# A change to a kernel

A Trainium2 kernel in raw Bass. Each change is traced through the code before it is run; then its result is given, and at the end why.

## The inputs

From the reference program:

~~~python
D_MODEL = 1024
BATCH = 1
SEQ = 512
DEPTH = 1
HG_WIDTH = D_MODEL // 2
HG_HEAD_DIM = 128
HG_HEADS = HG_WIDTH // HG_HEAD_DIM
ML_WIDTH = D_MODEL - HG_WIDTH
ML_V_DIM = 128
ML_HEADS = ML_WIDTH // ML_V_DIM
ML_QK_DIM = ML_V_DIM // 2
D_MIX = HG_WIDTH + ML_WIDTH
CONV_WIDTH = 4
D_FF = 2816
CHUNK = 64
EPS = 1e-6
SPLIT_SIZES = (HG_WIDTH, HG_WIDTH, HG_WIDTH, HG_WIDTH,
               ML_HEADS * ML_QK_DIM, ML_HEADS * ML_QK_DIM,
               ML_WIDTH, ML_WIDTH,
               ML_HEADS, ML_HEADS)
D_IN = 4 * HG_WIDTH + 2 * ML_HEADS * ML_QK_DIM + 2 * ML_WIDTH + 2 * ML_HEADS
DEPTH_2 = 2
MEM_LEN = 256
SGU_BLOCK = 128
A_GROUPS = 4
A_WIDTH = D_MODEL // 2
A_GROUP_DIM = A_WIDTH // A_GROUPS
POOL_WINDOWS = (2, 4, 8, 16)
B_WIDTH = D_MODEL // 2
B_GROUP_DIM = B_WIDTH // len(POOL_WINDOWS)
C_WIDTH = D_MODEL
CONV_K = 3
XATTN_HEADS = 4
XATTN_HEAD_DIM = D_MODEL // XATTN_HEADS
D_FF_2 = ((8 * D_MODEL // 3 + 127) // 128) * 128
FFN_CONV_K = 3
LN_EPS = 1e-5
def setup_inputs(seed=0):
    out = dict(first_inputs(seed))
    for name, value in second_inputs(seed + 1).items():
        if name != "x":
            out[name + "_2"] = value
    return out
def setup_inputs(seed=0):
    import zlib
    import numpy as np
    out = dict(_drawn_inputs(seed))
    spreads = {}
    factors = {'conv_b': 4.13,
     'sgu_ln_g_2': 6.784,
     'sgu_ln_b_2': 24.619,
     'sgu_b_2': 3.022,
     'ffn_conv_b_2': 8.0,
     'pool_scale_2': 3.492}
    for name, (base, spread) in spreads.items():
        noise = np.random.default_rng([zlib.crc32(name.encode()), seed]).standard_normal(out[name].shape)
        drawn = base * np.exp(spread * noise) if base else spread * noise
        out[name] = __import__('jax').numpy.asarray(drawn.astype(out[name].dtype))
    for name, factor in factors.items():
        out[name] = (out[name] * factor).astype(out[name].dtype)
    return out
~~~

## The kernel

This version passes the check below. Parts that the changes do not touch are left out, as marked.

~~~python
import concourse.bass as bass
from concourse import mybir
from contextlib import ExitStack
P = 128
T = 512
D = 1024
KD = D // P
FF = 2816
KF = FF // P
MEM = 256
NT = T // P
HEADS = 4
# ... lines 13 to 16 left out
SLOTS = 4
# ... lines 18 to 20 left out
OUTS = ["down0", "mixout", "down1", "about", "wo0", "down2", "cout", "wo1", "down3"]
U0, UNITS, IN0, USED0, _u, _in, _used = {}, {}, {}, {}, 0, 0, 0
for _name, _n in PHASES:
    U0[_name], UNITS[_name] = _u, _n
# ... lines 25 to 33 left out
TURN0 = {n: NT * i for i, n in enumerate(["start"] + OUTS)}
RMS_FIRST = {n: NT * i for i, n in enumerate(["down0", "mixout", "down1"])}
RMS_SECOND = {n: NT * i for i, n in enumerate(["start", "down0", "mixout"])}
# ... lines 37 to 46 left out
def build(nc, a):
    f32, f32r, u32 = mybir.dt.float32, mybir.dt.float32r, mybir.dt.uint32
    ACT, ALU, AX = mybir.ActivationFunctionType, mybir.AluOpType, mybir.AxisListType
    V, S, G = nc.vector, nc.scalar, nc.gpsimd
    ctx = ExitStack()
    with ctx:
        KB = 1024
# ... lines 54 to 58 left out
        a_hi = at("a_hi", [P, KD, T], f32r, 16 * KB)
        a_lo = at("a_lo", [P, KD, T], f32r, 32 * KB)
# ... lines 61 to 64 left out
        ident = at("ident", [P, P], f32, C0)
# ... lines 66 to 69 left out
        eps6, eps5, one, primed, eps24 = (small[:, n:n + 1] for n in range(5))
# ... lines 71 to 75 left out
        def arena(name, shape, dt, kb):
            return at(name, shape, dt, A0 + kb * KB)
# ... lines 78 to 123 left out
        gv = arena("gv", [P, NT, T], f32, 0)
        ug = arena("ug", [P, 4, T], f32, 8)
        PAD = 16
        pool = [arena(f"pool{n}", [P, 4, PAD + T], f32, 16 + 8.5 * n) for n in range(3)]
        ab_rows = arena("ab_rows", [P, 3, T], f32, 42)
        ws_t = arena("ws_t", [P, 4, P], f32, 48)
        pool_w = arena("pool_w", [P, 4, P], f32, 50)
        inv_cnt = arena("inv_cnt", [P, 4, PAD], f32, 52)
        bn = arena("bn", [P, NT, 6], f32, 52.5)
        mv4 = arena("mv4", [P, NT, 2], f32, 53)
        rs4 = arena("rs4", [P, NT], f32, 53.5)
# ... lines 135 to 140 stand in the diff
        k_mem = arena("k_mem", [P, KD, MEM], f32, 80)
        v_mem = arena("v_mem", [P, 2, D], f32, 0)
        q_at = arena("q_at", [P, KD, T], f32, 8)
# ... lines 144 to 149 stand in the diff
            return ctx.enter_context(nc.semaphore(name))
        w_loaded = [sem(f"w_loaded{s}") for s in range(SLOTS)]
        w_hi_done = sem("w_hi_done")
        w_split = sem("w_split")
        gemm_done = sem("gemm_done")
        out_used = sem("out_used")
        y_done = sem("y_done")
# ... lines 157 to 178 left out
        a_lo_tok = sem("a_lo_tok")
        a_hi_k = sem("a_hi_k")
        a_even = sem("a_even")
        a_odd = sem("a_odd")
# ... lines 183 to 191 left out
        dve_link = sem("dve_link")
        act_link = sem("act_link")
        SIG = {n: sem(n) for n in """gate_rows_mm c_columns_mm mlstm_m_mm mlstm_scores_mm mlstm_num_mm mlstm_den_mm cum_decay_mm
            keys_transposed rest_decay_mm state_add_mm level_scores_mm hgrn_out_mm attn_scores_mm probs_transposed
            attn_out_mm spatial_mm pool_mm mlstm_weight mlstm_square mlstm_rms gate_w_hi
            lb_sigmoid mconv_start mqk_ready f_row_log mlstm_v exp_neg_m
            mlstm_gate hgrn_input logf_ready cum_decay keys_fm rest_decay q_decay
            chunk_decay level_exp hgrn_square hgrn_rms sgu_v sgu_u sgu_std
# ... lines 200 to 206 left out
        def gemm_at(name, u, m=1):
            return 2 * (IN0[name] + u) + m + 1
# ... lines 209 to 216 left out
        def freed(name, u):
            kind, n = name.rstrip("0123"), int(name[-1]) if name[-1].isdigit() else 0
            if kind == "up":
                return ffn_banks, KF * n + u + 1
            if kind == "mixin":
                if u < 2:
                    return SIG["mconv_done"], 2 * u + 2
                if u < 4:
# ... lines 225 to 235 stand in the diff
        def hi_at(name, k=KD - 1):
            return GEN[name] + place(name, k) + 1
        def low_at(name, k):
            return (a_odd if k % 2 else a_even), GEN[name] // 2 + place(name, k) // 2 + 1
# ... lines 240 to 251 left out
        def _(sp):
# ... lines 253 to 329 left out
                sp.dma_start(a["out"][t], x[:, t, :]).then_inc(out_s, 16)
# ... lines 331 to 340 stand in the diff
                    gp.wait_ge(SIG["keys_decayed"], 1)
                elif l == 2:
# ... lines 343 to 346 left out
                mid = g[:, :, 0, hs - 1:hs].broadcast_to([P, HEADS * T // (2 * hs), hs])
                G.tensor_tensor(d[:, :, 1, :], g[:, :, 1, :], mid, ALU.subtract)
# ... lines 349 to 357 stand in the diff
            PARTS = ((w_hi, a_hi), (w_lo, a_hi), (w_hi, a_lo))
# ... lines 359 to 368 stand in the diff
                        last = mm(bank[:, b + m, cols], w[:, s, c0:c0 + P], act_in[:, k, cols],
                                  start=(k == 0 and j == 0), stop=(k == KD - 1 and j == 2))
                return last
            def feature_units(name, first, last):
                for u in range(first, last):
                    pe.wait_ge(w_split, U0[name] + u + 1)
                    bank_wait(name, u)
                    for m in range(2):
                        feature_tile(name, u, m, slice(0, T)).then_inc(gemm_done, 1)
            def head_units(name, gen):
                early, late = slice(0, T // 2), slice(T // 2, T)
# ... lines 380 to 397 left out
            def token_tile(name, u, t):
                s, b = (U0[name] + u) % SLOTS, 2 * (u % 2) + t // 2
                c0 = (t % 2) * 256
                for k in range(KD):
                    for j, (w, act_in) in enumerate(PARTS):
                        last = mm(bank[:, b, c0:c0 + 256], act_in[:, k, tok(t)], w[:, s, k * 256:k * 256 + 256],
                                  start=(k == 0 and j == 0), stop=(k == KD - 1 and j == 2))
                return last
            def token_units(name, first, last):
                for u in range(first, last):
                    pe.wait_ge(w_split, U0[name] + u + 1)
                    bank_wait(name, u)
                    for m in range(2):
                        token_tile(name, u, 2 * m)
                        token_tile(name, u, 2 * m + 1).then_inc(gemm_done, 1)
# ... lines 413 to 435 left out
            def down(name, f):
                n = UNITS[name]
                def part(u, t):
                    return rows_part(name, u, t, (h_hi, h_lo), lambda u: 2 * u, u == 0, u == n - 1)
# ... lines 440 to 449 left out
                for t in range(NT):
# ... lines 451 to 456 left out
                    if t == NT - 1:
                        last.then_inc(out_used, 1)
                    part(n - 1, t).then_inc(y_done, 1)
            def mix_out(name):
# ... lines 461 to 467 stand in the diff
                    pe.wait_ge(a_hi_k, hi_at(name, k + 1))
                    pe.wait_ge(*low_at(name, k))
                    pe.wait_ge(*low_at(name, k + 1))
# ... lines 471 to 489 left out
                for n, half in enumerate((order[:2], order[2:])):
                    for u in range(2):
# ... lines 492 to 500 left out
                        if n == 1:
                            last.then_inc(out_used, 1)
                ready(2)
                ready(3)
                for t in range(NT):
                    last = part(2, t)
# ... lines 507 to 534 stand in the diff
            def mlstm_rows():
# ... lines 536 to 667 left out
            def memory_unit(phase, u):
# ... lines 669 to 675 left out
                for m in range(2):
                    for k in range(KD):
                        for j, (w, src) in enumerate(((w_hi, mem_hi), (w_hi, mem_lo), (w_lo, mem_hi))):
# ... lines 679 to 681 left out
                            else:
                                ops = (src[:, k, m * P:(m + 1) * P], w[:, s, k * 256:k * 256 + 256])
                            last = mm(bank[:, b + m, 0:MEM], *ops,
# ... lines 685 to 722 stand in the diff
                    mm(bank[:, 4 + g, :], pool_w[:, g, :], pool[2][:, g, PAD:PAD + T],
# ... lines 724 to 731 stand in the diff
                    last.then_inc(SIG["spatial_mm"], 1)
# ... lines 733 to 766 left out
            mix_out("mixout")
# ... lines 768 to 791 stand in the diff
                if layer:
                    head_units("cin", "down2")
                    feature_units("cin", 2, 12)
                mix_out(name)
                for u in range(8):
                    memory_unit(f"kv{layer}", u)
# ... lines 798 to 806 stand in the diff
        @block.scalar
        def _(act):
            links = [0]
            split_to = [0]
            def link(ins):
                links[0] += 1
                ins.then_inc(act_link, 1)
                act.wait_ge(act_link, links[0])
            def split_upto(g):
                for u in range(split_to[0], min(g + 1, N_UNITS)):
                    act.wait_ge(w_loaded[u % SLOTS], 16 * (u // SLOTS + 1))
                    S.activation(w_hi[:, u % SLOTS, :], raw[:, u % SLOTS, :], ACT.Copy).then_inc(w_hi_done, 1)
                    split_to[0] = u + 1
            def prime_sqrt():
                S.activation(primed, one, ACT.Sqrt)
            def first_rms(name, t):
# ... lines 823 to 826 left out
                S.activation(stat[:, t, 0:1], stat[:, t, 0:1], ACT.Sqrt, scale=(4.0 if half else 1.0) / D,
                             bias=eps24 if half else eps6).then_inc(rms_first, 1)
# ... lines 829 to 836 left out
            def ln_root(name, t):
                act.wait_ge(ln_var, LN0[name] + t + 1)
                S.activation(stat[:, t, 2:3], stat[:, t, 1:2], ACT.Sqrt, bias=eps5).then_inc(ln_sd, 1)
            def take_turned(gen, t):
                act.wait_ge(turned, TURN0[gen] + t + 1)
                S.activation(a_hi[:, :, tok(t)], pair(turn_bank(gen, t)), ACT.Copy).then_inc(a_hi_tok, 1)
# ... lines 843 to 864 left out
            def rms_out(name, again):
                end = U0[name] + UNITS[name]
# ... lines 867 to 885 left out
                take_turned(name, 3)
# ... lines 887 to 903 stand in the diff
                split_upto(end)
# ... lines 905 to 1042 left out
            for k in range(HEADS, KD):
                S.activation(a_hi[:, k, :], mgate[:, k - HEADS, :], ACT.Copy).then_inc(a_hi_k, 1)
            for k in range(HEADS):
                act.wait_ge(SIG["hgrn_y"], k + 1)
                S.activation(a_hi[:, k, :], hgate[:, k, :], ACT.Copy).then_inc(a_hi_k, 1)
            rms_out("mixout", True)
# ... lines 1049 to 1068 stand in the diff
                split_upto(ab + u + 2)
                act.wait_ge(gemm_done, gemm_at("ab", u))
                S.activation(ug[:, 2 * (u - 4):2 * (u - 4) + 2, :], bank[:, 2 * (u % 2):2 * (u % 2) + 2, :],
                             ACT.Gelu_apprx_tanh).then_inc(SIG["sgu_u"], 1)
            for k in (4, 5, 6, 7, 0, 1, 2, 3):
                act.wait_ge(*((SIG["ab_ya"], k + 1) if k < 4 else (SIG["ab_yb"], k - 3)))
                src = ug[:, k, :] if k < 4 else pool[1][:, k - 4, PAD:PAD + T]
                S.activation(a_hi[:, k, :], src, ACT.Copy).then_inc(a_hi_k, 1)
            for layer in range(2):
                if layer == 1:
                    ci, cw = U0["cin"], VCOL["c_conv_w_2"]
                    for u in range(12):
# ... lines 1081 to 1085 left out
                        if u < 8:
                            b = 2 * (u % 2)
                            act.wait_ge(gemm_done, gemm_at("cin", u, 0))
                            if u >= 2:
                                act.wait_ge(SIG["c_product"], u - 2 + 1)
                            S.activation(cc[:, u % 2, :], bank[:, b, :], ACT.Copy).then_inc(SIG["c_gate"], 1)
# ... lines 1092 to 1100 stand in the diff
                    act.wait_ge(gemm_done, gemm_at(f"kv{layer}", u))
                    dst = k_mem[:, 2 * u:2 * u + 2, :] if u < 4 else v_mem[:, :, (u - 4) * 256:(u - 3) * 256]
                    S.activation(dst, bank[:, 2 * (u % 2):2 * (u % 2) + 2, 0:MEM], ACT.Copy).then_inc(SIG["mem_kv"], 1)
# ... lines 1104 to 1107 left out
                for u in range(8):
                    split_upto(kv + u + 2)
                    mem_out(u)
# ... lines 1111 to 1121 stand in the diff
                    if h >= 2:
# ... lines 1123 to 1147 stand in the diff
        @block.vector
        def _(dve):
            links = [0]
            split_to = [0]
            def link(ins):
                links[0] += 1
                ins.then_inc(dve_link, 1)
                dve.wait_ge(dve_link, links[0])
            def split_upto(g):
                for u in range(split_to[0], min(g + 1, N_UNITS)):
                    dve.wait_ge(w_hi_done, u + 1)
                    V.tensor_tensor(w_lo[:, u % SLOTS, :], raw[:, u % SLOTS, :], w_hi[:, u % SLOTS, :],
                                    ALU.subtract).then_inc(w_split, 1)
                    split_to[0] = u + 1
# ... lines 1162 to 1181 left out
            def add_ln(name, t):
                dve.wait_ge(y_done, Y0[name] + t + 1)
                V.scalar_tensor_tensor(x[:, t, :], x[:, t, :], ALPHA, wide(t), ALU.mult, ALU.add).then_inc(y_taken, 1)
                dve.wait_ge(y_taken, Y0[name] + t + 1)
                V.bn_stats(bnl[:, t, 0:6], x[:, t, 0:T])
                link(V.bn_stats(bnl[:, t, 6:12], x[:, t, T:D]))
                V.bn_aggr(stat[:, t, 0:2], bnl[:, t, :]).then_inc(ln_var, 1)
                dve.wait_ge(ln_var, LN0[name] + t + 1)
                link(V.scalar_tensor_tensor(ln_u[:, t % 2, :], x[:, t, :], stat[:, t, 0:1], rows_ab[:, 0, :],
                                            ALU.subtract, ALU.mult))
            def norm_ln(name, t):
                dve.wait_ge(ln_sd, LN0[name] + t + 1)
                link(V.reciprocal(stat[:, t, 3:4], stat[:, t, 2:3]))
                V.scalar_tensor_tensor(x[:, t, :], ln_u[:, t % 2, :], stat[:, t, 3:4], rows_ab[:, 1, :],
                                       ALU.mult, ALU.add).then_inc(x_tok if name != "down3" else x_final, 1)
            def low_turned(gen, t):
                dve.wait_ge(a_hi_tok, TURN0[gen] + t + 1)
                V.tensor_tensor(a_lo[:, :, tok(t)], pair(turn_bank(gen, t)), a_hi[:, :, tok(t)],
                                ALU.subtract).then_inc(a_lo_tok, 1)
# ... lines 1201 to 1221 left out
            def rms_out(name, again):
                end = U0[name] + UNITS[name]
# ... lines 1224 to 1240 left out
                    norm_rms(name, 3)
                split_upto(end + 2)
# ... lines 1243 to 1249 stand in the diff
                add_ln(name, 1)
                norm_ln(name, 1)
                if name == "down3":
# ... lines 1253 to 1284 stand in the diff
                    dve.wait_ge(SIG["mlstm_den_mm"], h)
                for s in range(NT):
                    V.tensor_scalar(mp[:, s * T + s * P:(s + 1) * T], bank[:, 4, s * P:T],
                                    ct[:, 0, s, h:h + 1], 0.0, ALU.add, ALU.min).then_inc(SIG["mlstm_arg"], 1)
# ... lines 1289 to 1462 left out
            for n in range(NT):
                dve.wait_ge(SIG["hgrn_square"], n + 1)
                ins = V.tensor_reduce(hcol[:, n, :], lev[1][:, n, :].rearrange("p (h v) -> p h v", h=HEADS), AX.X, ALU.add)
# ... lines 1466 to 1477 left out
            for h in range(HEADS):
                c0 = VCOL["hgrn_norm"] + h
                V.scalar_tensor_tensor(hgate[:, h, :], bank[:, 4 + h, :], vec[:, c0:c0 + 1], hgate[:, h, :],
                                       ALU.mult, ALU.mult).then_inc(SIG["hgrn_y"], 1)
            low_parts("mixout", lambda k: hgate[:, k, :], (0, 2))
            rms_out("mixout", True)
# ... lines 1484 to 1512 stand in the diff
                    dst = pool[1 + n % 2]
                    link(V.tensor_tensor(dst[:, g, PAD:PAD + T], src[:, g, PAD:PAD + T],
                                         src[:, g, PAD - (1 << n):PAD - (1 << n) + T], ALU.add))
                    src = dst
                first, rest = slice(PAD, 2 * PAD), slice(2 * PAD, PAD + T)
                link(V.tensor_tensor(src[:, g, first], src[:, g, first], inv_cnt[:, g, :], ALU.mult))
# ... lines 1519 to 1533 stand in the diff
                b4 = bank[:, 4 + g, :].rearrange("p (n c) -> p n c", c=P)
# ... lines 1535 to 1537 left out
                V.tensor_tensor(ug[:, g, :], ug[:, g, :], gate, ALU.mult).then_inc(SIG["ab_ya"], 1)
            low_parts("about", lambda k: ug[:, k, :], (0, 2))
            for layer in range(2):
                if layer == 1:
                    ci, cw = U0["cin"], VCOL["c_conv_w_2"]
                    for u in range(12):
# ... lines 1544 to 1556 left out
                        else:
                            j = 2 * (u - 8)
# ... lines 1559 to 1569 stand in the diff
                rows_ready(end)
# ... lines 1571 to 1573 left out
                for u in range(8):
                    split_upto(kv + u + 2)
# ... lines 1576 to 1585 stand in the diff
                    V.tensor_scalar(at_s[:, p, 1, :], at_s[:, p, 0, :], -(256.0 ** -0.5), None,
                                    ALU.mult).then_inc(SIG["attn_max"], 1)
                def divide(h):
                    p = h % 2
                    dve.wait_ge(SIG["attn_exp"], 16 * layer + 4 * h + 4)
                    link(V.reciprocal(at_s[:, p, 0, :], at_s[:, p, 2, :]))
# ... lines 1592 to 1617 stand in the diff
def kernel(**inputs):
# ... lines 1619 to 1621 left out
    def tiles(w, order):
        n = w.shape[1] // P
        w = w.reshape(KD, P, n, P).transpose(2, 1, 0, 3)[np.asarray(order)]
        return w.reshape(len(order) // 2, 2, P, KD * P).transpose(0, 2, 1, 3).reshape(-1, P, FULL)
    def columns(w, first, n):
        w = w[:, first:first + 256 * n]
        return w.reshape(KD, P, n, 256).transpose(2, 1, 0, 3).reshape(n, P, FULL)
    def weight_rows(w, order=None):
        n = w.shape[0] // (2 * P)
        w = w.reshape(n, 2, P, D).transpose(0, 2, 1, 3).reshape(n, P, FULL)
        return w if order is None else w[np.asarray(order)]
# ... lines 1633 to 1635 left out
    mix, ab, cin = i["w_mix_in"][0], i["ab_w_in_2"][0], i["c_w_in_2"][0]
    late = (2, 3, 0, 1)
    full = [tiles(i["ffn1_w_in"][0], both(0, KF)), weight_rows(i["ffn1_w_out"][0]),
            tiles(mix[:, :3584], [16, 17, 18, 19]), columns(mix, 2560, 2), tiles(mix[:, :3584], [24, 25, 26, 27]),
            columns(mix, 512, 2), columns(mix, 1024, 2),
# ... lines 1641 to 1647 stand in the diff
            full += [tiles(cin, [t for j in range(8) for t in (8 + j, 16 + j)] + list(range(8))),
# ... lines 1649 to 1662 left out
    for layer in range(2):
# ... lines 1664 to 1693 left out
~~~

## The check

Each version is built for the chip and then run in the instruction-level simulator with its race detector on. The run must end, and the outputs must be finite and agree with the reference within bounds. A version can fail by a data race, a semaphore race, a deadlock, NaN or inf, wrong values, a read of memory that it has not written, or a refusal by the build. The simulator fills memory that was never written with NaN and refuses most reads of bytes that still belong to an earlier tile.

## Change 1, to the kernel above

~~~diff
--- before.py
+++ after.py
@@ -135,6 +135,8 @@
         cc = arena("cc", [P, 2, T], f32, 0)
         ch = arena("ch", [P, 2, T], f32, 4)
         yc = arena("yc", [P, KD, T], f32, 8)
+        y_hi = arena("y_hi", [P, KD, T], f32r, 24)
+        y_lo = arena("y_lo", [P, KD, T], f32r, 40)
         mem_raw = arena("mem_raw", [P, KD, MEM], f32, 56)
         mem_hi = arena("mem_hi", [P, KD, MEM], f32r, 64)
         mem_lo = arena("mem_lo", [P, KD, MEM], f32r, 72)
@@ -144,6 +146,8 @@
         pe_at = arena("pe_at", [P, 2, NT, MEM], f32, 24)
         p_t = arena("p_t", [P, 2, 2, T], f32, 32)
         o32 = arena("o32", [P, 2, T], f32, 40)
+        o_hi = arena("o_hi", [P, KD, T], f32r, 48)
+        o_lo = arena("o_lo", [P, KD, T], f32r, 64)
         at_s = arena("at_s", [P, 2, 3, NT], f32, 44)
         bank = ctx.enter_context(nc.psum_tensor("bank", [P, 8, T], f32))
         def sem(name):
@@ -225,11 +229,9 @@
                     return SIG["mlstm_v"], u - 1
                 return (SIG["mlstm_gate"], u - 3) if u < 6 else (SIG["hgrn_input"], u - 5)
             if kind == "ab":
-                return (SIG["sgu_v"], SIG["pool_in"], SIG["sgu_u"])[u // 2], u % 2 + 1
+                return (SIG["pool_in"], SIG["sgu_v"], SIG["sgu_u"])[u // 2], u % 2 + 1
             if kind == "kv":
                 return SIG["mem_kv"], 8 * n + u + 1
-            if kind == "q":
-                return SIG["attn_q"], 4 * n + u + 1
             return (SIG["c_product"], u + 1) if u < 8 else (SIG["c_y"], u - 7)
         def place(name, k):
             return (k + HEADS) % KD if name in ("mixout", "about") else k
@@ -331,10 +333,10 @@
             sp.wait_ge(out_s, 16 * NT)
         @block.gpsimd
         def _(gp):
-            def low_odd(gen, src):
+            def low_odd(gen, src, hi=a_hi, lo=a_lo):
                 for k in (5, 7, 1, 3) if gen in ("mixout", "about") else (1, 3, 5, 7):
                     gp.wait_ge(a_hi_k, hi_at(gen, k))
-                    G.tensor_tensor(a_lo[:, k, :], src(k), a_hi[:, k, :], ALU.subtract).then_inc(a_odd, 1)
+                    G.tensor_tensor(lo[:, k, :], src(k), hi[:, k, :], ALU.subtract).then_inc(a_odd, 1)
             for l, hs in enumerate(LEVELS):
                 if l == 0:
                     gp.wait_ge(SIG["cum_decay"], 1)
@@ -349,9 +351,9 @@
                 G.tensor_tensor(d[:, :, 0, :], mid, g[:, :, 0, :], ALU.subtract).then_inc(SIG["level_diff"], 1)
             low_odd("mixout", lambda k: hgate[:, k, :] if k < HEADS else mgate[:, k - HEADS, :])
             low_odd("about", lambda k: ug[:, k, :] if k < 4 else pool[1][:, k - 4, PAD:PAD + T])
-            low_odd("wo0", lambda k: o32[:, k % 2, :])
-            low_odd("cout", lambda k: yc[:, k, :])
-            low_odd("wo1", lambda k: o32[:, k % 2, :])
+            low_odd("wo0", lambda k: o32[:, k % 2, :], o_hi, o_lo)
+            low_odd("cout", lambda k: yc[:, k, :], y_hi, y_lo)
+            low_odd("wo1", lambda k: o32[:, k % 2, :], o_hi, o_lo)
         @block.tensor
         def _(pe):
             mm = nc.tensor.matmul
@@ -359,10 +361,9 @@
             def bank_wait(name, u):
                 if u >= 2:
                     pe.wait_ge(*freed(name, u - 2))
-                elif name[0] == "q":
-                    pe.wait_ge(*freed(f"kv{name[-1]}", 6 + u))
-            def feature_tile(name, u, m, cols):
-                s, b = (U0[name] + u) % SLOTS, 2 * (u % 2)
+            def feature_tile(name, u, m, cols, b=None):
+                s = (U0[name] + u) % SLOTS
+                b = 2 * (u % 2) if b is None else b
                 for k in range(KD):
                     for j, (w, act_in) in enumerate(PARTS):
                         c0 = (m * KD + k) * P
@@ -461,7 +462,8 @@
                 def k_of(u):
                     return (2 * u + HEADS) % KD if name in ("mixout", "about") else 2 * u
                 def part(u, t):
-                    return rows_part(name, u, t, (a_hi, a_lo), k_of, u == 0, u == 3)
+                    acts = (y_hi, y_lo) if name == "cout" else (a_hi, a_lo)
+                    return rows_part(name, u, t, acts, k_of, u == 0, u == 3)
                 def ready(u):
                     pe.wait_ge(w_split, U0[name] + u + 1)
                     k = k_of(u)
@@ -507,28 +509,6 @@
                     if t == NT - 1:
                         last.then_inc(out_used, 1)
                     part(3, t).then_inc(y_done, 1)
-            def attention_out(layer):
-                name = f"wo{layer}"
-                def part(u, t):
-                    return rows_part(name, u, t, (a_hi, a_lo), lambda u: 2 * u, u == 0, u == 3)
-                for u in range(4):
-                    pe.wait_ge(w_split, U0[name] + u + 1)
-                    pe.wait_ge(a_hi_k, hi_at(name, 2 * u + 1))
-                    pe.wait_ge(*low_at(name, 2 * u))
-                    pe.wait_ge(*low_at(name, 2 * u + 1))
-                    for t in range(2):
-                        last = part(u, t)
-                        if u == 3:
-                            last.then_inc(y_done, 1)
-                pe.wait_ge(SIG["attn_o32"], 4 * layer + 4)
-                for u in range(4):
-                    last = part(u, 2)
-                last.then_inc(y_done, 1)
-                turn(name, 0)
-                turn(name, 1)
-                for u in range(4):
-                    last = part(u, 3)
-                    last.then_inc(out_used if u < 3 else y_done, 1)
             def warm(n):
                 for _ in range(n):
                     mm(bank[:, 4, 0:P], ident[:, :], ones[:, :], start=True, stop=True)
@@ -685,38 +665,95 @@
                                       start=(k == 0 and j == 0), stop=(k == KD - 1 and j == 2))
                     last.then_inc(gemm_done, 1)
             def attention(layer):
-                pe.wait_ge(*freed(f"q{layer}", 3))
-                def score_mm(h):
-                    b = 2 * (h % 2)
-                    if h >= 2:
-                        pe.wait_ge(SIG["attn_probs"], 4 * layer + h - 2 + 1)
+                qn, wn = f"q{layer}", f"wo{layer}"
+                a0 = 4 * layer
+                def queries(u, m):
+                    if m == 0:
+                        pe.wait_ge(w_split, U0[qn] + u + 1)
+                    if u:
+                        pe.wait_ge(SIG["attn_q"], 8 * layer + 2 * u - 1 + m)
+                    elif m == 0:
+                        pe.wait_ge(*freed(f"kv{layer}", 6))
+                    feature_tile(qn, u, m, slice(0, T), 0).then_inc(gemm_done, 1)
+                def scores_of(h):
+                    b = 2 + 2 * (h % 2)
+                    pe.wait_ge(SIG["attn_q"], 8 * layer + 2 * h + 2)
+                    if h == 0:
+                        pe.wait_ge(*freed(f"kv{layer}", 7))
+                    elif h >= 2:
+                        pe.wait_ge(SIG["attn_o32"], a0 + h - 1)
                     for t in range(NT):
                         for d in range(2):
                             last = mm(bank[:, b + t // 2, (t % 2) * MEM:(t % 2) * MEM + MEM],
                                       q_at[:, 2 * h + d, t * P:(t + 1) * P], k_mem[:, 2 * h + d, :],
                                       start=(d == 0), stop=(d == 1))
                     last.then_inc(SIG["attn_scores_mm"], 1)
-                score_mm(0)
-                score_mm(1)
-                for g in range(HEADS):
-                    pe.wait_ge(SIG["attn_probs"], 4 * layer + g + 1)
-                    if g:
-                        pe.wait_ge(SIG["probs_t"], 4 * layer + g)
+                def probs_turn(h):
+                    pe.wait_ge(SIG["attn_probs"], a0 + h + 1)
+                    if h:
+                        pe.wait_ge(SIG["probs_t"], a0 + h)
                     for m in range(2):
                         for t in range(NT):
-                            last = nc.tensor.transpose(bank[:, 4 + m, t * P:(t + 1) * P],
-                                                       pe_at[:, g % 2, t, m * P:(m + 1) * P], ident[:, :])
+                            last = nc.tensor.transpose(bank[:, 6 + m, t * P:(t + 1) * P],
+                                                       pe_at[:, h % 2, t, m * P:(m + 1) * P], ident[:, :])
                     last.then_inc(SIG["probs_transposed"], 1)
-                    if g + 2 < HEADS:
-                        score_mm(g + 2)
-                    pe.wait_ge(SIG["probs_t"], 4 * layer + g + 1)
-                    if g:
-                        pe.wait_ge(SIG["attn_o32"], 4 * layer + g)
+                def values_of(h):
+                    b = 2 + 2 * (h % 2)
+                    pe.wait_ge(SIG["probs_t"], a0 + h + 1)
                     for d in range(2):
                         for m in range(2):
-                            last = mm(bank[:, 6 + d, :], v_mem[:, m, (2 * g + d) * P:(2 * g + d + 1) * P],
-                                      p_t[:, g % 2, m, :], start=(m == 0), stop=(m == 1))
+                            last = mm(bank[:, b + d, :], v_mem[:, m, (2 * h + d) * P:(2 * h + d + 1) * P],
+                                      p_t[:, h % 2, m, :], start=(m == 0), stop=(m == 1))
                     last.then_inc(SIG["attn_out_mm"], 1)
+                def part(u, t):
+                    if t == 0:
+                        pe.wait_ge(w_split, U0[wn] + u + 1)
+                        pe.wait_ge(a_hi_k, hi_at(wn, 2 * u + 1))
+                        pe.wait_ge(*low_at(wn, 2 * u))
+                        pe.wait_ge(*low_at(wn, 2 * u + 1))
+                    if u == 0 and t == 0:
+                        pe.wait_ge(SIG["attn_q"], 8 * layer + 8)
+                    elif u == 0 and t < 3:
+                        pe.wait_ge(SIG["attn_o32"], a0 + 2 + t)
+                    return rows_part(wn, u, t, (o_hi, o_lo), lambda u: 2 * u, u == 0, u == 3)
+                queries(0, 0)
+                queries(0, 1)
+                queries(1, 0)
+                scores_of(0)
+                queries(1, 1)
+                queries(2, 0)
+                scores_of(1)
+                probs_turn(0)
+                queries(2, 1)
+                values_of(0)
+                queries(3, 0)
+                scores_of(2)
+                probs_turn(1)
+                queries(3, 1)
+                values_of(1)
+                part(0, 0)
+                scores_of(3)
+                probs_turn(2)
+                part(1, 0)
+                values_of(2)
+                probs_turn(3)
+                part(0, 1)
+                values_of(3)
+                part(1, 1)
+                part(2, 0)
+                part(2, 1)
+                part(3, 0).then_inc(y_done, 1)
+                part(3, 1).then_inc(y_done, 1)
+                part(0, 2)
+                part(0, 3).then_inc(out_used, 1)
+                part(1, 2)
+                part(2, 2)
+                turn(wn, 0)
+                turn(wn, 1)
+                part(3, 2).then_inc(y_done, 1)
+                part(1, 3).then_inc(out_used, 1)
+                part(2, 3).then_inc(out_used, 1)
+                part(3, 3).then_inc(y_done, 1)
             def ab_pool():
                 for g in range(4):
                     pe.wait_ge(SIG["pooled"], g + 1)
@@ -724,8 +761,8 @@
                        start=True, stop=True).then_inc(SIG["pool_mm"], 1)
             def ab_spatial():
                 pe.wait_ge(SIG["sgu_v_ready"], 1)
-                pe.wait_ge(SIG["ab_yb"], 4)
                 for g in range(4):
+                    pe.wait_ge(SIG["ab_yb"], g + 1)
                     for n in range(NT):
                         last = mm(bank[:, 4 + g, n * P:(n + 1) * P], gv[:, n, g * P:(g + 1) * P],
                                   ws_t[:, g, :], start=True, stop=True)
@@ -768,24 +805,10 @@
             head_units("up1", "mixout")
             feature_units("up1", 2, KF)
             down("down1", 1)
-            pe.wait_ge(a_lo_tok, TURN0["down1"] + 2)
-            for u in range(2):
-                pe.wait_ge(w_split, U0["ab"] + u + 1)
-                token_tile("ab", u, 0)
-                if u:
-                    turn("down1", 3)
-                token_tile("ab", u, 1)
-                if not u:
-                    turn("down1", 2)
-            for t in (2, 3):
-                pe.wait_ge(a_lo_tok, TURN0["down1"] + t + 1)
-                for u in range(2):
-                    last = token_tile("ab", u, t)
-                    if t == 3:
-                        last.then_inc(gemm_done, 2)
-            feature_units("ab", 2, 5)
+            head_units("ab", "down1")
+            token_units("ab", 2, 4)
+            feature_units("ab", 4, 6)
             ab_pool()
-            feature_units("ab", 5, 6)
             ab_spatial()
             for layer in range(2):
                 name = ("about", "cout")[layer]
@@ -798,9 +821,7 @@
                     if u < NT:
                         turn(name, u)
                 pe.wait_ge(a_lo_tok, TURN0[name] + NT)
-                feature_units(f"q{layer}", 0, 4)
                 attention(layer)
-                attention_out(layer)
                 head_units(f"up{2 + layer}", f"wo{layer}")
                 feature_units(f"up{2 + layer}", 2, KF)
                 down(f"down{2 + layer}", 2 + layer)
@@ -887,17 +908,17 @@
             def ln_out(name):
                 end = U0[name] + UNITS[name]
                 if name[0] == "w":
-                    split_upto(end - 1)
                     prime_sqrt()
                     ln_root(name, 0)
                     ln_root(name, 1)
-                    ln_root(name, 2)
+                    split_upto(end)
                     take_turned(name, 0)
                     take_turned(name, 1)
-                    split_upto(end)
+                    ln_root(name, 2)
+                    split_upto(end + 1)
                     ln_root(name, 3)
+                    take_turned(name, 2)
                     split_upto(end + 2)
-                    take_turned(name, 2)
                     take_turned(name, 3)
                     return
                 out_begins(name)
@@ -1049,20 +1070,21 @@
             up(1)
             rms_out("down1", False)
             ab = U0["ab"]
-            for u in range(2):
-                split_upto(ab + u + 2)
+            split_upto(ab + 3)
+            for u in (0, 1):
                 act.wait_ge(gemm_done, gemm_at("ab", u))
-                S.activation(gv[:, :, u * 256:(u + 1) * 256],
-                             bank[:, 2 * u:2 * u + 2, :].rearrange("p b (t c) -> p (b t) c", t=2),
-                             ACT.Gelu_apprx_tanh).then_inc(SIG["sgu_v"], 1)
+                S.activation(pool[0][:, 2 * u:2 * u + 2, PAD:PAD + T], bank[:, 2 * u:2 * u + 2, :],
+                             ACT.Copy).then_inc(SIG["pool_in"], 1)
             for u in (2, 3):
                 split_upto(ab + u + 2)
+                b = 2 * (u % 2)
                 act.wait_ge(gemm_done, gemm_at("ab", u))
-                S.activation(pool[0][:, 2 * (u - 2):2 * (u - 2) + 2, PAD:PAD + T],
-                             bank[:, 2 * (u % 2):2 * (u % 2) + 2, :], ACT.Copy).then_inc(SIG["pool_in"], 1)
-                if u == 2:
-                    act.wait_ge(SIG["sgu_stats"], 4)
-                    S.activation(rs4[:, :], mv4[:, :, 1], ACT.Sqrt, bias=eps5).then_inc(SIG["sgu_std"], 1)
+                S.activation(gv[:, :, (u - 2) * 256:(u - 1) * 256],
+                             bank[:, b:b + 2, :].rearrange("p b (t c) -> p (b t) c", t=2),
+                             ACT.Gelu_apprx_tanh).then_inc(SIG["sgu_v"], 1)
+            act.wait_ge(SIG["sgu_stats"], 4)
+            S.activation(rs4[:, :], mv4[:, :, 1], ACT.Sqrt, bias=eps5).then_inc(SIG["sgu_std"], 1)
+            split_upto(ab + 6)
             act.wait_ge(mem_in, 16)
             S.activation(mem_hi[:, :, :], mem_raw[:, :, :], ACT.Copy).then_inc(SIG["mem_hi_done"], 1)
             for u in (4, 5):
@@ -1092,9 +1114,10 @@
                         if u == 9:
                             act.wait_ge(mem_in, 32)
                             S.activation(mem_hi[:, :, :], mem_raw[:, :, :], ACT.Copy).then_inc(SIG["mem_hi_done"], 1)
-                    act.wait_ge(SIG["c_y"], 4)
-                    for k in range(KD):
-                        S.activation(a_hi[:, k, :], yc[:, k, :], ACT.Copy).then_inc(a_hi_k, 1)
+                        if u >= 8:
+                            act.wait_ge(SIG["c_y"], u - 7)
+                            for k in (2 * u - 16, 2 * u - 15):
+                                S.activation(y_hi[:, k, :], yc[:, k, :], ACT.Copy).then_inc(a_hi_k, 1)
                 end = ("about", "cout")[layer]
                 kv = U0[f"kv{layer}"]
                 def mem_out(u):
@@ -1111,11 +1134,10 @@
                     if u < NT:
                         take_turned(end, u)
                 q0 = U0[f"q{layer}"]
-                for u in range(4):
-                    split_upto(q0 + u + 2)
-                    act.wait_ge(gemm_done, gemm_at(f"q{layer}", u))
-                    S.activation(q_at[:, 2 * u:2 * u + 2, :], bank[:, 2 * (u % 2):2 * (u % 2) + 2, :],
-                                 ACT.Copy).then_inc(SIG["attn_q"], 1)
+                w0 = U0[f"wo{layer}"]
+                def queries_out(u, m):
+                    act.wait_ge(gemm_done, gemm_at(f"q{layer}", u, m))
+                    S.activation(q_at[:, 2 * u + m, :], bank[:, m, :], ACT.Copy).then_inc(SIG["attn_q"], 1)
                 scale = 256.0 ** -0.5
                 def exps(h):
                     act.wait_ge(SIG["attn_max"], 4 * layer + h + 1)
@@ -1123,25 +1145,42 @@
                         act.wait_ge(SIG["probs_transposed"], 4 * layer + h - 1)
                     for t in range(NT):
                         S.activation(pe_at[:, h % 2, t, :],
-                                     bank[:, 2 * (h % 2) + t // 2, (t % 2) * MEM:(t % 2) * MEM + MEM],
+                                     bank[:, 2 + 2 * (h % 2) + t // 2, (t % 2) * MEM:(t % 2) * MEM + MEM],
                                      ACT.Exp, scale=scale, bias=at_s[:, h % 2, 1, t:t + 1],
                                      accum_out=at_s[:, h % 2, 2, t:t + 1]).then_inc(SIG["attn_exp"], 1)
                 def transposed(g):
                     act.wait_ge(SIG["probs_transposed"], 4 * layer + g + 1)
-                    S.activation(p_t[:, g % 2, :, :], bank[:, 4:6, :], ACT.Copy).then_inc(SIG["probs_t"], 1)
-                exps(0)
-                exps(1)
-                transposed(0)
-                for g in range(HEADS):
-                    if g + 2 < HEADS:
-                        exps(g + 2)
-                    if g + 1 < HEADS:
-                        transposed(g + 1)
-                    if g < 2:
-                        split_upto(U0[f"wo{layer}"] + 2 + g)
+                    S.activation(p_t[:, g % 2, :, :], bank[:, 6:8, :], ACT.Copy).then_inc(SIG["probs_t"], 1)
+                def out_high(g):
                     act.wait_ge(SIG["attn_o32"], 4 * layer + g + 1)
                     for d in range(2):
-                        S.activation(a_hi[:, 2 * g + d, :], o32[:, d, :], ACT.Copy).then_inc(a_hi_k, 1)
+                        S.activation(o_hi[:, 2 * g + d, :], o32[:, d, :], ACT.Copy).then_inc(a_hi_k, 1)
+                queries_out(0, 0)
+                split_upto(q0 + 2)
+                queries_out(0, 1)
+                queries_out(1, 0)
+                split_upto(q0 + 3)
+                exps(0)
+                queries_out(1, 1)
+                queries_out(2, 0)
+                split_upto(w0)
+                transposed(0)
+                exps(1)
+                queries_out(2, 1)
+                split_upto(w0 + 1)
+                out_high(0)
+                queries_out(3, 0)
+                transposed(1)
+                exps(2)
+                queries_out(3, 1)
+                split_upto(w0 + 2)
+                out_high(1)
+                transposed(2)
+                exps(3)
+                split_upto(w0 + 3)
+                transposed(3)
+                out_high(2)
+                out_high(3)
                 ln_out(f"wo{layer}")
                 up(2 + layer)
                 ln_out(f"down{2 + layer}")
@@ -1243,7 +1282,8 @@
                 low_turned(name, 3)
             def ln_out(name):
                 end = U0[name] + UNITS[name]
-                split_upto(end if name[0] == "d" else end - 1)
+                if name[0] == "d":
+                    split_upto(end)
                 rows_ready(name)
                 add_ln(name, 0)
                 norm_ln(name, 0)
@@ -1253,32 +1293,26 @@
                     for t in (2, 3):
                         add_ln(name, t)
                         norm_ln(name, t)
-                elif name[0] == "d":
-                    low_turned(name, 0)
-                    add_ln(name, 2)
-                    norm_ln(name, 2)
+                    return
+                if name[0] == "w":
+                    split_upto(end)
+                low_turned(name, 0)
+                if name[0] == "w":
                     low_turned(name, 1)
-                    add_ln(name, 3)
-                    split_upto(end + 1)
-                    norm_ln(name, 3)
-                    low_turned(name, 2)
-                    split_upto(end + 2)
-                    low_turned(name, 3)
-                else:
-                    add_ln(name, 2)
-                    norm_ln(name, 2)
-                    low_turned(name, 0)
+                add_ln(name, 2)
+                norm_ln(name, 2)
+                if name[0] == "d":
                     low_turned(name, 1)
-                    split_upto(end)
-                    add_ln(name, 3)
-                    norm_ln(name, 3)
-                    split_upto(end + 2)
-                    low_turned(name, 2)
-                    low_turned(name, 3)
-            def low_parts(gen, srcs, ks=(0, 2, 4, 6)):
+                add_ln(name, 3)
+                split_upto(end + 1)
+                norm_ln(name, 3)
+                low_turned(name, 2)
+                split_upto(end + 2)
+                low_turned(name, 3)
+            def low_parts(gen, srcs, ks, hi=a_hi, lo=a_lo):
                 for k in ks:
                     dve.wait_ge(a_hi_k, hi_at(gen, k))
-                    V.tensor_tensor(a_lo[:, k, :], srcs(k), a_hi[:, k, :], ALU.subtract).then_inc(a_even, 1)
+                    V.tensor_tensor(lo[:, k, :], srcs(k), hi[:, k, :], ALU.subtract).then_inc(a_even, 1)
             def mlstm_args(h):
                 dve.wait_ge(SIG["mlstm_m_mm"], h + 1)
                 if h:
@@ -1484,29 +1518,13 @@
             up(1)
             rms_out("down1", False)
             ab = U0["ab"]
-            for u in range(2):
-                split_upto(ab + u + 2)
-            dve.wait_ge(SIG["sgu_v"], 2)
-            for t in range(NT):
-                link(V.bn_stats(bn[:, t, :], gv[:, t, :]))
-                V.bn_aggr(mv4[:, t, :], bn[:, t, :]).then_inc(SIG["sgu_stats"], 1)
-            split_upto(ab + 4)
-            dve.wait_ge(SIG["pool_in"], 2)
-            split_upto(ab + 5)
+            split_upto(ab + 3)
             for n in range(3):
-                V.memset(pool[n][:, :, 0:PAD], 0.0)
-            dve.wait_ge(SIG["sgu_std"], 1)
-            link(V.reciprocal(rs4[:, :], rs4[:, :]))
-            for t in range(NT):
-                ins = V.tensor_scalar(gv[:, t, :], gv[:, t, :], mv4[:, t, 0:1], rs4[:, t:t + 1], ALU.subtract, ALU.mult)
+                ins = V.memset(pool[n][:, :, 0:PAD], 0.0)
             link(ins)
             for n in range(4):
                 dve.wait_ge(ab_in[n], 16)
-            link(V.tensor_tensor(gv[:, :, :], gv[:, :, :], ab_rows[:, 0:1, :].broadcast_to([P, NT, T]), ALU.mult))
-            V.memset(ws_t[64:128, :, 0:64], 0.0)
-            V.tensor_tensor(gv[:, :, :], gv[:, :, :], ab_rows[:, 1:2, :].broadcast_to([P, NT, T]),
-                            ALU.add).then_inc(SIG["sgu_v_ready"], 1)
-            split_upto(ab + 6)
+            dve.wait_ge(SIG["pool_in"], 2)
             for g in range(4):
                 src = pool[0]
                 for n in range(g + 1):
@@ -1519,15 +1537,31 @@
                 V.tensor_tensor(pool[2][:, g, first], src[:, g, first], pool[0][:, g, first], ALU.subtract)
                 V.scalar_tensor_tensor(pool[2][:, g, rest], src[:, g, rest], 1.0 / (2 << g), pool[0][:, g, rest],
                                        ALU.mult, ALU.subtract).then_inc(SIG["pooled"], 1)
+                if g == 1:
+                    split_upto(ab + 4)
+            split_upto(ab + 5)
+            dve.wait_ge(SIG["sgu_v"], 2)
+            for t in range(NT):
+                link(V.bn_stats(bn[:, t, :], gv[:, t, :]))
+                V.bn_aggr(mv4[:, t, :], bn[:, t, :]).then_inc(SIG["sgu_stats"], 1)
+            dve.wait_ge(SIG["sgu_std"], 1)
+            link(V.reciprocal(rs4[:, :], rs4[:, :]))
+            for t in range(NT):
+                ins = V.tensor_scalar(gv[:, t, :], gv[:, t, :], mv4[:, t, 0:1], rs4[:, t:t + 1], ALU.subtract, ALU.mult)
+            link(ins)
+            link(V.tensor_tensor(gv[:, :, :], gv[:, :, :], ab_rows[:, 0:1, :].broadcast_to([P, NT, T]), ALU.mult))
+            V.memset(ws_t[64:128, :, 0:64], 0.0)
+            V.tensor_tensor(gv[:, :, :], gv[:, :, :], ab_rows[:, 1:2, :].broadcast_to([P, NT, T]),
+                            ALU.add).then_inc(SIG["sgu_v_ready"], 1)
+            split_upto(ab + 6)
+            dve.wait_ge(SIG["mem_hi_done"], 1)
+            V.tensor_tensor(mem_lo[:, :, :], mem_raw[:, :, :], mem_hi[:, :, :], ALU.subtract).then_inc(SIG["mem_lo_done"], 1)
+            split_upto(ab + 7)
             for g in range(4):
                 dve.wait_ge(SIG["pool_mm"], g + 1)
                 c0 = VCOL["pool_scale_2"] + g
                 V.tensor_scalar(pool[1][:, g, PAD:PAD + T], bank[:, 4 + g, :], vec[:, c0:c0 + 1], None,
                                 ALU.mult).then_inc(SIG["ab_yb"], 1)
-            dve.wait_ge(SIG["mem_hi_done"], 1)
-            V.tensor_tensor(mem_lo[:, :, :], mem_raw[:, :, :], mem_hi[:, :, :], ALU.subtract).then_inc(SIG["mem_lo_done"], 1)
-            split_upto(ab + 7)
-            dve.wait_ge(SIG["sgu_u"], 2)
             low_parts("about", lambda k: pool[1][:, k - 4, PAD:PAD + T], (4, 6))
             for g in range(4):
                 dve.wait_ge(SIG["spatial_mm"], g + 1)
@@ -1559,11 +1593,11 @@
                             dve.wait_ge(gemm_done, gemm_at("cin", u))
                             V.tensor_tensor(yc[:, j:j + 2, :], yc[:, j:j + 2, :], bank[:, b:b + 2, :],
                                             ALU.mult).then_inc(SIG["c_y"], 1)
+                            low_parts("cout", lambda k: yc[:, k, :], (j,), y_hi, y_lo)
                         if u == 10:
                             dve.wait_ge(SIG["mem_hi_done"], 2)
                             V.tensor_tensor(mem_lo[:, :, :], mem_raw[:, :, :], mem_hi[:, :, :],
                                             ALU.subtract).then_inc(SIG["mem_lo_done"], 1)
-                    low_parts("cout", lambda k: yc[:, k, :])
                 end = ("about", "cout")[layer]
                 kv = U0[f"kv{layer}"]
                 split_upto(kv + 1)
@@ -1576,10 +1610,9 @@
                     if u < NT:
                         low_turned(end, u)
                 q0 = U0[f"q{layer}"]
-                for u in range(4):
-                    split_upto(q0 + u + 2)
+                w0 = U0[f"wo{layer}"]
                 def score_max(h):
-                    p, b = h % 2, 2 * (h % 2)
+                    p, b = h % 2, 2 + 2 * (h % 2)
                     dve.wait_ge(SIG["attn_scores_mm"], 4 * layer + h + 1)
                     link(V.tensor_reduce(at_s[:, p, 0, :], bank[:, b:b + 2, :].rearrange("p b (t m) -> p (b t) m", t=2),
                                          AX.X, ALU.max))
@@ -1592,26 +1625,36 @@
                     V.tensor_tensor(pe_at[:, p, :, :], pe_at[:, p, :, :],
                                     at_s[:, p, 0, :].unsqueeze(2).broadcast_to([P, NT, MEM]),
                                     ALU.mult).then_inc(SIG["attn_probs"], 1)
-                score_max(0)
-                score_max(1)
-                divide(0)
-                divide(1)
                 wo = f"wo{layer}"
-                for g in range(HEADS):
-                    if g + 2 < HEADS:
-                        dve.wait_ge(SIG["attn_probs"], 4 * layer + g + 1)
-                        score_max(g + 2)
-                        divide(g + 2)
+                def out_copy(g):
+                    b = 2 + 2 * (g % 2)
                     dve.wait_ge(SIG["attn_out_mm"], 4 * layer + g + 1)
                     if g:
                         dve.wait_ge(*low_at(wo, 2 * g - 2))
                         dve.wait_ge(*low_at(wo, 2 * g - 1))
-                    V.tensor_copy(o32[:, :, :], bank[:, 6:8, :]).then_inc(SIG["attn_o32"], 1)
-                    dve.wait_ge(a_hi_k, hi_at(wo, 2 * g))
-                    V.tensor_tensor(a_lo[:, 2 * g, :], o32[:, 0, :], a_hi[:, 2 * g, :],
-                                    ALU.subtract).then_inc(a_even, 1)
-                    if g < 2:
-                        split_upto(U0[wo] + 2 + g)
+                    V.tensor_copy(o32[:, :, :], bank[:, b:b + 2, :]).then_inc(SIG["attn_o32"], 1)
+                split_upto(q0 + 2)
+                score_max(0)
+                split_upto(q0 + 3)
+                divide(0)
+                split_upto(w0)
+                score_max(1)
+                divide(1)
+                out_copy(0)
+                split_upto(w0 + 1)
+                low_parts(wo, lambda k: o32[:, k % 2, :], (0,), o_hi, o_lo)
+                score_max(2)
+                divide(2)
+                out_copy(1)
+                split_upto(w0 + 2)
+                low_parts(wo, lambda k: o32[:, k % 2, :], (2,), o_hi, o_lo)
+                score_max(3)
+                divide(3)
+                split_upto(w0 + 3)
+                out_copy(2)
+                low_parts(wo, lambda k: o32[:, k % 2, :], (4,), o_hi, o_lo)
+                out_copy(3)
+                low_parts(wo, lambda k: o32[:, k % 2, :], (6,), o_hi, o_lo)
                 ln_out(wo)
                 up(2 + layer)
                 ln_out(f"down{2 + layer}")
@@ -1641,7 +1684,7 @@
             tiles(mix[:, :3584], [0, 1, 2, 3]), tiles(mix[:, :3584], [12, 13, 14, 15]),
             weight_rows(i["w_mix_out"][0], late),
             tiles(i["ffn2_w_in"][0], both(0, KF)), weight_rows(i["ffn2_w_out"][0]),
-            columns(ab, 512, 2), tiles(ab, [8, 9, 10, 11, 0, 1, 2, 3]), weight_rows(i["ab_w_out_2"][0], late)]
+            tiles(ab, [8, 9, 10, 11]), columns(ab, 512, 2), tiles(ab, [0, 1, 2, 3]), weight_rows(i["ab_w_out_2"][0], late)]
     for layer in range(2):
         wkv = i["xa_wkv_2"][layer]
         if layer:
~~~

### Trace

1. Hunks in order.
 - Arena: adds `y_hi` 24–40 KB, `y_lo` 40–56, `o_hi` 48–64, `o_lo` 64–80.
 - `freed`: "ab" reordered, "q" dropped.
 - GpSimd: `low_odd` gains `hi`/`lo` targets.
 - PE: `feature_tile` takes a bank; cout reads `y_hi`/`y_lo`; `attention_out` is merged into `attention` with new banks; spatial waits per group; ab starts with `head_units`.
 - ACT: `ln_out` splits move; ab, cin and attention are reordered.
 - DVE: the same three are reordered, and two waits go (`sgu_u`, and `attn_probs` before `score_max`).
 - Host: the ab weight order changes.

2. Arena overlaps. `o32` is 40–44 KB. `at_s` starts at 44 KB and takes 2·3·4·4 = 96 bytes, so it stays below 48. `o_lo` ends at 80, where `k_mem` begins. `o_hi` lies over `ws_t`, `pool_w` and `mem_raw`, and `o_lo` over `mem_hi`/`mem_lo`. The last readers of these are ab, cin and kv work. The first `o_hi` write waits on `attn_o32`, which follows `attn_out_mm`, issued by PE after kv. Could the second `mem_raw` load land under `o_hi` of layer 0? Its issuing line is left out. The two mem copies in the printed code wait for `mem_in` 16 and 32, the second during cin; nothing printed puts the reload inside layer 0 attention.

3. `y_hi`/`y_lo` lie over `pe_at`, `p_t`, `o32`, `at_s` and part of `o_hi`. In layer 1 the cout matmuls precede the scores on PE, and matmuls complete in program order. `score_max` waits for `attn_scores_mm` and `exps` for `attn_max`, so later writers are behind cout's readers. `yc` (8–24 KB) does not meet `y_hi`. Every byte read as `y_*` or `o_*` is written under that name by ACT, DVE or GpSimd first.

4. ab weights and banks. `tiles(ab,[8..11])` are units 0 and 1, the columns from 512 are units 2 and 3, and tiles 0–3 are units 4 and 5. The new `freed` gives `pool_in` 1, 2 for units 2, 3 and `sgu_v` 1, 2 for units 4, 5, which matches ACT's readers. Unit 2 as a token unit fills banks 0–1 and unit 3 banks 2–3; ACT reads `b = 2 * (u % 2)`. The body of `head_units` is left out; it already serves up1 with two feature units.

5. ab progress. DVE splits through ab+3, waits for `pool_in` 2, and splits ab+4 at g = 1; ACT split ab+4 at u = 2. PE unit 4 needs that split and `sgu_v` 1. ACT then waits for `sgu_stats` 4; DVE reaches it after `split_upto(ab + 5)`, already supplied by ACT at u = 3. `sgu_std` releases DVE. ab+6 and ab+7 come from ACT after units 2 and 3 have been multiplied. No cycle. `ab_spatial` overwrites bank 4+g only after `ab_yb` g+1, so its earlier reader is finished.

6. Does removing the `sgu_u` wait expose `ug`? DVE multiplies `ug` after `low_parts("about", ..., (4, 6))`, which waits for `a_hi_k` from ACT copies queued behind both Gelu instructions. The Trainium skill's PSUM page calls ScalarE's queue strict FIFO. The gap is closed by that later completion.

7. Query banks. Queries use bank m. `queries(1,0)` waits for `attn_q` 1, (1,1) for 2, (2,0) for 3, and (3,1) for 6: each is the ACT copy of the preceding occupant. `scores_of(h)` needs 2h+2 tiles. Scores and values use banks 2–3 for even h and 4–5 for odd; h = 2 waits for `attn_o32` 1 and h = 3 for 2. Transposes use 6–7 with the `probs_t` waits. kv frees 0–1 at unit 6 and 2–3 at unit 7, both awaited. Indices start from 8·layer and 4·layer.

8. Attention order. ACT's `exps(0)` needs `scores_of(0)`, which needs only two query copies. `transposed(0)` follows split w0, whose slot was freed by query unit 0. `exps(1)` needs `score_max(1)`, placed after DVE's split w0. `out_high(0)` needs `out_copy(0)`, after `divide(1)` and `values_of(0)`. In the middle, `part(0,0)` needs `attn_q` 8, copied before `out_high(1)`, and `scores_of(3)` needs `out_copy(1)`. At the end `probs_turn(3)` needs `divide(3)` after `exps(3)`, itself after `transposed(2)`. Every wait points backwards.

9. Does dropping the `attn_probs` wait let `score_max(2)` overwrite `at_s` still read by `divide(0)`? Between them `out_copy(0)` waits for `attn_out_mm` 1, which follows `probs_turn(0)`, which waited for `attn_probs` 1. `out_copy(1)` does the same for h = 3. `o32` is reused after `low_at(wo, 2g-2)` and 2g-1, and both low parts waited for ACT's copies. Ordered.

10. wo output. `part(0,0)` waits for all query copies; `part(0,1)` for `attn_o32` 3 and `part(0,2)` for 4, the last users of banks 2–3 and 4–5 if `wide(t)` is the pair at 2t (its line is left out). For t = 3, `values_of(3)` already waited for `probs_t` 4. `y_done` rises four times in t order, and `out_used` three times, each on the unit's last use. `split_upto(end)` needs `part(0,3)`, issued before the two turns; the turns need DVE's norms 0 and 1, which precede DVE's split. end+1 needs `part(1,3)`, after the turns. No cycle. Turn banks are left out.

11. cout. Before, every `a_hi` copy followed `c_y` 4; now k = 0, 1 follow `c_y` 1. Can PE write banks 0–3 while DVE still reads units 10 and 11? `ready(0)` no longer implies `c_y` 4. The lines with `order` and any bank waits in `mix_out` are left out, so the printed lines neither show a collision nor exclude one. The counts hold: eight `a_hi_k`, four `a_even`, four `a_odd`, and DVE's `low_parts` waits for copies that ACT makes at the same u.

12. Weighing. No printed step fails. The riskiest new access shown is `score_max(2)` over `at_s`, closed by `out_copy`'s `dve.wait_ge(SIG["attn_out_mm"], 4 * layer + g + 1)`. The remaining doubt is the early cout start on banks 0–3, a possible PSUM race that depends on unseen waits. The forecast is a pass, with a data race as the alternative.

Verdict before the run: it passes the check (chance of passing: 64 in 100).

### Result

The version passed the check. It also gave the right result on a Trainium2 chip.

## Why change 1 passed

A near version failed with a data race:

~~~text
RaceCondition: Single-core race (core 0)
READ(pool0_113) without proper synchronization with prior op WRITE(pool0_113) which is DVE instruction #432, but this READ is only synchronized with DVE instructions through #430.
Prior Instruction I-15593 : DVE Memset out=[dt.float32@pool0_113_set:[[2112, 128], [528, 4], [1, 16]]] mode=Const constant=0 
Current Instruction I-15601 : DVE TensorTensor wait:S[pool_in]>=2 out=[dt.float32@pool1_114_set+16:[[2112, 128], [1, 512]]] in=[dt.float32@pool0_113_set+16:[[2112, 128], [1, 512]], dt.float32@pool0_113_set+15:[[2112, 128], [1, 512]]] op=AluOpType.add  update:S[dve_link]++1
~~~

From that version to this one:

~~~diff
--- before.py
+++ after.py
@@ -1521,5 +1521,6 @@
             split_upto(ab + 3)
             for n in range(3):
-                V.memset(pool[n][:, :, 0:PAD], 0.0)
+                ins = V.memset(pool[n][:, :, 0:PAD], 0.0)
+            link(ins)
             for n in range(4):
                 dve.wait_ge(ab_in[n], 16)
~~~

The easiest place to break was the moved pad memset. Before the change, `V.memset(pool[n][:, :, 0:PAD], 0.0)` had many DVE instructions behind it, `link(V.reciprocal(...))` and later linked ones among them, before the pool sums read the pads. The change puts the memsets just before those sums; only waits stand between. The first sum reads `src[:, g, PAD - (1 << n):PAD - (1 << n) + T]`, element 15 at n = 0, the last pad element.

In this version `ins = V.memset(...)` and `link(ins)` make the third memset increment `dve_link` and DVE wait for it. Without them the near version stops: its message names the Memset on `pool0_113` (elements 0 to 15 of each 528 row) and the TensorTensor reading from +15, whose only printed wait is `S[pool_in]>=2`. That is ACT's signal and says nothing of DVE's memset.

The rule comes from the message, and the skill's VectorE page agrees: the DRAIN does not make a same-engine read-after-write safe; a semaphore does. Linking only the last memset was enough for the checker for all three. The failing version's chip run is not shown.

The trace in hindsight. No step decided this case: the trace never examines the memset moved ahead of the pool sums, nor `link(ins)`. Step 5 runs that block for progress only.

Step 9 names its closing order rightly, and step 12's choice of `score_max(2)` as riskiest shown access missed the pads.

In step 2, "`o32` is 40–44 KB" and 96 bytes for `at_s` recount correctly. 

Steps 4, 10 and 11 rest on left-out lines (`head_units`, `wide(t)` and turn banks, `mix_out`'s waits); step 2 on the unseen reload. The result settles step 11's doubt about cout's banks for the checker, and the reload and turn-bank doubts likewise; the chip's right result agrees.

To carry over. When a change moves a write on VectorE close before its reader on the same engine, check that a semaphore wait that covers that write (on it, on a later VectorE compute instruction, or on a signal whose engine had itself waited for it) or an explicit drain stands between them.
